# A change to a kernel

A Trainium2 kernel in raw Bass. Each change is traced through the code before it is run; then its result is given, and at the end why.

## The inputs

From the reference program:

~~~python
D_MODEL = 2048
BATCH = 1
SEQ = 512
DEPTH = 1
PLE_DIM = 256
D_CONV = D_MODEL // 2
CONV_K = 3
D_REC = D_MODEL // 2
HG_HEAD_DIM = 128
HG_HEADS = D_REC // HG_HEAD_DIM
HG_VDIM = D_REC // HG_HEADS
CHUNK = 64
EPS = 1e-6
LB_FLOOR = 1e-30
IN_SPLITS = [D_CONV, D_CONV, D_CONV, D_CONV,
             D_REC, D_REC, D_REC, D_REC,
             D_MODEL, D_MODEL]
IN_COLS = sum(IN_SPLITS)
ATTN_WIDTH = D_MODEL // 2
HEAD_DIM_ATTN = 128
N_HEADS_ATTN = ATTN_WIDTH // HEAD_DIM_ATTN
DILATION_PATTERNS = ((128, 1), (512, 4), (2048, 16))
RET_WIDTH = D_MODEL // 2
N_HEADS_RET = 4
RET_V_DIM = RET_WIDTH // N_HEADS_RET
RET_QK_DIM = RET_V_DIM // 2
RET_CHUNK = 128
MIX_WIDTH = ATTN_WIDTH + RET_WIDTH
IN_SPLIT_SIZES = (ATTN_WIDTH, ATTN_WIDTH, ATTN_WIDTH, ATTN_WIDTH,
                  N_HEADS_RET * RET_QK_DIM, N_HEADS_RET * RET_QK_DIM, RET_WIDTH, RET_WIDTH)
IN_PROJ_WIDTH = sum(IN_SPLIT_SIZES)
NORM_EPS = 1e-6
MASK_VALUE = -1e30
_drawn_inputs = setup_inputs
def setup_inputs(seed=0):
    out = dict(first_inputs(seed))
    for name, value in second_inputs(seed + 1).items():
        if name != "x":
            out[name + "_2"] = value
    return out
def setup_inputs(seed=0):
    import zlib
    import numpy as np
    out = dict(_drawn_inputs(seed))
    spreads = {}
    factors = {'norm_mix_g': 3.964,
     'hg_norm_g': 8.0,
     'ple_norm_g': 8.0,
     'final_norm_g': 2.703,
     'norm_gain_2': 8.0,
     'b_ada_2': 3.572,
     'final_gain_2': 2.844}
    for name, (base, spread) in spreads.items():
        noise = np.random.default_rng([zlib.crc32(name.encode()), seed]).standard_normal(out[name].shape)
        drawn = base * np.exp(spread * noise) if base else spread * noise
        out[name] = __import__('jax').numpy.asarray(drawn.astype(out[name].dtype))
    for name, factor in factors.items():
        out[name] = (out[name] * factor).astype(out[name].dtype)
    return out
~~~

## The kernel

This version passes the check below. Parts that the changes do not touch are left out, as marked.

~~~python
from collections import deque
import numpy as np
import concourse.bass as bass
from concourse import mybir
F32 = mybir.dt.float32
F32R = mybir.dt.float32r
F16 = mybir.dt.float16
U16 = mybir.dt.uint16
ALU = mybir.AluOpType
ACT = mybir.ActivationFunctionType
S = 512
D = 2048
# ... lines 13 to 17 left out
SIG = "sigmoid_and_others"
NRAW, NSPL = 4, 3
AHEAD = 2
NDENSE = 6
# ... lines 22 to 24 left out
for _n, _w in [("mix_g", 16), ("conv", 24), ("lb", 8), ("hg_g", 8), ("ple_g", 16), ("fin_g", 16),
               ("ng", 16), ("b_ada", 48), ("fg2", 16)]:
# ... lines 27 to 29 left out
class Signal:
    def __init__(self, nc, name, by=1):
        self.sem, self.by, self.n, self.at = nc.alloc_semaphore(name), by, 0, {}
    def step(self, *events):
        self.n += self.by
        for e in events:
            assert e not in self.at, e
            self.at[e] = self.n
        return self.by
class Engine:
    def __init__(self, e):
        self.e, self.met, self.table = e, {}, None
    def wait_ge(self, signal, value):
        if self.met.get(signal, 0) < value:
            self.e.wait_ge(signal.sem, value)
            self.met[signal] = value
    def use(self, table):
        if table != self.table:
            self.e.preload_act_table_set(table)
            self.table = table
# ... lines 50 to 79 left out
def idle(n):
    for _ in range(n):
        yield
class Turns:
    def __init__(self):
        self.chores, self.specials, self.pace, self.owed = deque(), deque(), 1.0, 0.0
# ... lines 86 to 104 left out
        self.part, self.n = part, 0
# ... lines 106 to 110 left out
def _plan():
    cg, bg, xa, za, q, fl, iv, og = [1024 * i for i in range(8)]
    ga, gb = 8192, 10240
    def add(name, w, row0, nk, col0):
        GROUPS.append((name, w, row0, nk, col0))
    for half in range(2):
        for name, c in (("fl", fl), ("q", q), ("iv", iv), ("cg", cg), ("xa", xa), ("bg", bg), ("za", za)):
            add((name, half), "w_in", 0, 16, c + 512 * half)
    for half in range(2):
# ... lines 120 to 127 left out
    for g in range(4):
        add(("gate", g), "w_gate", 0, 16, 512 * g)
# ... lines 130 to 137 left out
_plan()
NK = {name: nk for name, _, _, nk, _ in GROUPS}
FIRST = {}
UNITS = []
# ... lines 142 to 148 stand in the diff
KEPT = range(FIRST["out", 3], FIRST["out", 3] + NKEPT)
LASTU = range(FIRST["out", 3], len(UNITS))
KORDER = list(range(8, 16)) + list(range(8))
SEVEN = range(FIRST["ga", 0], FIRST["wa", 0])
PRODUCTS = ("11", "12", "s2", "s3", "s1", "s4", "22")
SLOT = {"11": 0, "12": 1, "22": 2, "s3": 3, "s1": 4, "s2": 5, "s4": 6}
FIRST_HALF, SECOND_HALF = slice(0, 256), slice(256, 512)
NADA = 7
YPLACE = [j // 2 + 4 * (j % 2) for j in range(8)]
ADA_ZONES = (28, 98)
SQUARES_AFTER = {112: (1, 4), 140: (4, 8), 168: (8, 12)}
def hi_upto(n, k):
    if n < 2:
        return k + 1
    return min(n + AHEAD if n or k else 0, len(UNITS) - 1) + 1
def lo_upto(n, k):
    return hi_upto(n, k) if n < 2 else min(hi_upto(n, k), n + AHEAD + k % 2)
def load_upto(n, k):
    return min(lo_upto(n, k) + NRAW, len(UNITS))
def feed_upto(k, nk, ahead):
    return min((k if k < 2 else k - k % 2 + 1) + 1 + ahead, nk)
def build(nc, xT, pT, vec, logits, cst, masks, ident, w_in, w_a, w_b, w_o, w_gate, w_proj,
          w_ada, crow, w_in2, w_out2, fg2row, out):
    weights = {"w_in": w_in, "w_a": w_a, "w_b": w_b, "w_o": w_o, "w_gate": w_gate, "w_proj": w_proj,
               "w_in2": w_in2, "w_out2": w_out2}
    T, A, V, G, Y = (Engine(e) for e in (nc.tensor, nc.scalar, nc.vector, nc.gpsimd, nc.sync))
    base = 16512
    def sb(name, shape, dt, at):
        return nc.alloc_sbuf_tensor_at(name, [128] + shape, dt, offset=base + at)
# ... lines 178 to 185 stand in the diff
    ONE0 = sb("ONE0", [128], F32, 73728 + 10 * 2048)
    IDN = sb("IDN", [128], F32, C0 + 512)
    MASK = sb("MASK", [8, 128], U16, C0 + 1024)
    VV = sb("V", [NVEC], F32, C0 + 3072)
    MOD = sb("MOD", [48], F32, C0 + 3072 + 4 * NVEC)
    SM = sb("SM", [96], F32, C0 + 3264 + 4 * NVEC)
    LOGI = sb("LOGI", [8], F32, C0 + 3648 + 4 * NVEC)
    W0 = C0 + 3680 + 4 * NVEC
# ... lines 194 to 200 left out
        return KEPT_L[:, m - KEPT[0]] if m in KEPT else WL[:, m % NSPL]
    WH7 = [sb(f"WH7_{u}", [7, 256], F32R, at) for u, at in enumerate((W0 + 80896, W0 + 24576, 16384))]
    WL7 = [sb(f"WL7_{u}", [7, 256], F32R, at) for u, at in enumerate((W0 + 92160, W0 + 73728, 23552))]
# ... lines 204 to 211 stand in the diff
        return SUMS[0 if n < 2 else (n + 1) % 2]
    def raw_blocks(m):
        return RAW[:, m % NRAW].rearrange("p a (b c) -> p (a b) c", c=256)
    def split_free(m):
        if m in SEVEN:
            n = m - SEVEN[0]
            if n < 2:
                return [(xlo, ("t2", 7))]
            return [(dense, ("unit", m - 3 if n > 2 else SEVEN[0] - 1))]
        if m - SEVEN[-1] in (1, 2, 3):
            return [(dense, ("unit", SEVEN[-2])), (lo, SEVEN[-1])]
        if m in KEPT:
            return [(xlo, ("y", KORDER[-1])), (side, ("ao", 7))]
        if m in LASTU:
            return [(dense, ("unit", KEPT[0] - 1))]
        return [(dense, ("unit", m - NSPL))] * (m >= NSPL)
# ... lines 228 to 234 left out
    bank = [nc.alloc_psum_tensor(f"bank{i}", [128, 512], F32) for i in range(8)]
    dense = Signal(nc, "dense_matmuls")
    side = Signal(nc, "side_matmuls")
    hi = Signal(nc, "weights_hi")
    lo = Signal(nc, "weights_lo")
    xhi = Signal(nc, "operand_hi")
    xlo = Signal(nc, "operand_lo")
    ev_a = Signal(nc, "bank_read_by_act")
    ev_d = Signal(nc, "bank_read_by_dve")
# ... lines 244 to 246 left out
    raw = [Signal(nc, f"raw{i}", 16) for i in range(NRAW)]
# ... lines 248 to 263 left out
    held = {b: None for b in range(8)}
    banks = {}
    shared = [False]
    def take(n, low, high):
        got = [b for b in age if shared[0] or low <= b < high][:n]
        for b in got:
            age.remove(b)
            age.append(b)
        return got
    def special_bank(key, by, event):
        b = take(1, NDENSE, 8)[0]
        banks[key] = b
        was, held[b] = held[b], (by, event)
        return bank[b], was
    def free_by(name):
        return ev_a if name[0] in ("iv", "cg", "proj", "gate", "kr", "vr", "qa", "ka", "va") else ev_d
    pe_turns, act_turns, dve_turns, sp_turns = Turns(), Turns(), Turns(), Turns()
    def pe_dense(name, xh, xl, ready, swap=False, kmap=None, fed=False, cols=slice(0, 512)):
        nk = NK[name]
        mine = take(4, 0, NDENSE)
        banks[name] = mine
        gone = [held[b] for b in mine]
        for i, b in enumerate(mine):
            held[b] = (free_by(name), (name, i))
        for k in range(nk):
# ... lines 289 to 296 left out
            for q, i, parts in work:
# ... lines 298 to 306 left out
                for j in parts:
# ... lines 308 to 318 left out
                    ins = nc.tensor.matmul(bank[b][:, cols], l, r[:, cols], start=first, stop=final)
                    done = [(name, i)] * (j == 2 and q == nk - 1)
# ... lines 321 to 326 left out
    made = {"hi": 0, "lo": 0, "load": 0}
    def act_dense(name, feed=None, ahead=2):
        for k in range(NK[name]):
            n = FIRST[name] + k // 2
            while made["hi"] < hi_upto(n, k):
                m = made["hi"]
                made["hi"] += 1
                if m == 0:
                    yield from feed.upto(1)
                    A.wait_ge(ld["w0"], (yield ld["w0"], 0))
                    nc.scalar.copy(WH[:, 0, 0], RAW[:, 0, 0]).then_inc(hi.sem, hi.step("first"))
                    A.wait_ge(raw[0], (yield raw[0], 0))
                    nc.scalar.copy(WH[:, 0, 1], RAW[:, 0, 1]).then_inc(hi.sem, hi.step(0))
                    continue
                A.wait_ge(raw[m % NRAW], (yield raw[m % NRAW], m))
                for signal, event in split_free(m):
                    A.wait_ge(signal, (yield signal, event))
# ... lines 344 to 350 stand in the diff
                    A.wait_ge(dve, (yield dve, ("gated_weights", m)))
                nc.scalar.copy(high_of(m), RAW[:, m % NRAW]).then_inc(hi.sem, hi.step(m))
            if feed:
                yield from feed.upto(feed_upto(k, NK[name], ahead))
# ... lines 355 to 360 stand in the diff
            while made["lo"] < lo_upto(n, k):
                m = made["lo"]
                made["lo"] += 1
                if m == 0:
                    yield from feed.upto(1)
                    for k2, event in ((0, "first"), (1, 0)):
                        V.wait_ge(hi, (yield hi, event))
                        nc.vector.tensor_tensor(WL[:, 0, k2], RAW[:, 0, k2], WH[:, 0, k2].bitcast(F32), ALU.subtract
                                                ).then_inc(lo.sem, lo.step(event))
                    continue
                if m in SEVEN:
# ... lines 372 to 379 stand in the diff
                    nc.vector.tensor_tensor(WL7[u][:, 0:3], raw_blocks(m)[:, 0:3], WH7[u][:, 0:3].bitcast(F32),
                                            ALU.subtract).then_inc(lo.sem, lo.step(("plain", m)))
                    V.wait_ge(hi, (yield hi, m))
                    nc.vector.tensor_tensor(WL7[u][:, 3:7], sums_of(m)[:, :, :], WH7[u][:, 3:7].bitcast(F32),
                                            ALU.subtract).then_inc(lo.sem, lo.step(m))
                    continue
# ... lines 386 to 388 left out
                nc.vector.tensor_tensor(low_of(m), RAW[:, m % NRAW], high_of(m).bitcast(F32),
                                        ALU.subtract).then_inc(lo.sem, lo.step(m))
                if m + 1 in LASTU:
                    V.wait_ge(raw[(m + 1) % NRAW], (yield raw[(m + 1) % NRAW], m + 1))
                    V.wait_ge(ld["gate"], (yield ld["gate"], 1))
                    nc.vector.tensor_tensor(RAW[:, (m + 1) % NRAW], RAW[:, (m + 1) % NRAW], GB[:, :], ALU.mult
                                            ).then_inc(dve.sem, dve.step(("gated_weights", m + 1)))
                if 0 <= m - FIRST["qr", 0] < 8:
                    yield from shift_dve(m)
            if feed:
                yield from feed.upto(feed_upto(k, NK[name], ahead))
# ... lines 400 to 405 stand in the diff
            row, col = RAW[:, m % NRAW, k2], MOD[:, k:k + 1]
            if k == 0:
                V.wait_ge(dve, (yield dve, "mod"))
                nc.vector.tensor_scalar(BQ[:, :], row, col, None, ALU.mult).then_inc(dve.sem, dve.step(("bq", 0)))
            else:
                V.wait_ge(dve, (yield dve, ("bq", k - 1)))
                nc.vector.scalar_tensor_tensor(out=BQ[:, :], in0=row, scalar=col, in1=BQ[:, :], op0=ALU.mult,
                                               op1=ALU.add).then_inc(dve.sem, dve.step(("bq", k)))
    def load_unit():
        m = made["load"]
        made["load"] += 1
        w, row, col = UNITS[m]
        if m >= NRAW:
            Y.wait_ge(lo, (yield lo, m - NRAW))
            if 0 <= m - NRAW - FIRST["qr", 0] < 8:
# ... lines 421 to 430 stand in the diff
                          ).then_inc(raw[m % NRAW].sem, raw[m % NRAW].step(m))
    def sp_dense(name):
        for k in range(NK[name]):
            n = FIRST[name] + k // 2
            while made["load"] < load_upto(n, k):
                yield from load_unit()
# ... lines 437 to 488 stand in the diff
                                ).then_inc(ev_d.sem, ev_d.step(at["s2"]))
        nc.vector.tensor_tensor(quarter(out, 0, 0), quarter(out, 0, 0), product["12"], ALU.add
                                ).then_inc(ev_d.sem, ev_d.step(at["12"]))
# ... lines 492 to 498 stand in the diff
        nc.vector.tensor_tensor(quarter(out, 1, 1), quarter(out, 1, 0), product["s1"], ALU.add
                                ).then_inc(ev_d.sem, ev_d.step(at["s1"]))
        V.wait_ge(dense, (yield dense, at["s4"]))
        nc.vector.tensor_tensor(quarter(out, 0, 1), product["s4"], quarter(out, 0, 1), ALU.subtract
                                ).then_inc(ev_d.sem, ev_d.step(at["s4"]))
# ... lines 504 to 529 stand in the diff
        V.wait_ge(dve, (yield dve, ("o", 7)))
        V.wait_ge(o_turned, (yield o_turned, 7))
        V.wait_ge(o_turned2, (yield o_turned2, 7))
        def split(k):
            if k == 0:
                V.wait_ge(ya_spilled, (yield ya_spilled, 0))
            V.wait_ge(xhi, (yield xhi, ("t", k)))
            nc.vector.tensor_tensor(TXL[:, :, k], HF[k % 2][:, 3:6], TXH[:, :, k].bitcast(F32), ALU.subtract
                                    ).then_inc(xlo.sem, xlo.step(("t", k)))
        def split_second(k):
            V.wait_ge(xhi, (yield xhi, ("t2", k)))
            nc.vector.tensor_tensor(XL[:, k, SECOND_HALF], T2[:, k], XH[:, k, SECOND_HALF].bitcast(F32),
                                    ALU.subtract).then_inc(xlo.sem, xlo.step(("t2", k)))
        for u in range(8):
            t = HF[u % 2]
            if u > 1:
                V.wait_ge(xlo, (yield xlo, ("t", u - 2)))
            nc.vector.tensor_tensor(t[:, 0:4].rearrange("p (a b) c -> p a (b c)", a=2),
                                    XH[:, u:u + 9:8].bitcast(F32), XL[:, u:u + 9:8].bitcast(F32), ALU.add
# ... lines 549 to 554 left out
            nc.vector.tensor_tensor(T2[:, u], t[:, 3], t[:, 4], ALU.subtract).then_inc(dve.sem, dve.step(("t2", u)))
# ... lines 556 to 569 left out
    def token_sums_act():
        yield from idle(7)
        A.wait_ge(dve, (yield dve, ("o", 7)))
        def split_second(k):
            A.wait_ge(dense, (yield dense, ("unit", FIRST["og", 1] + k // 2)))
            nc.scalar.copy(XH[:, k, SECOND_HALF], T2[:, k]).then_inc(xhi.sem, xhi.step(("t2", k)))
        for u in range(8):
# ... lines 577 to 580 left out
            nc.scalar.copy(TXH[:, :, u], HF[u % 2][:, 3:6]).then_inc(xhi.sem, xhi.step(("t", u)))
# ... lines 582 to 586 left out
            yield
        yield from split_second(7)
    def weight_sums_dve(m):
        blocks, sums = raw_blocks(m), sums_of(m)
# ... lines 591 to 608 stand in the diff
            ins.then_inc(side.sem, side.step(event))
    def ones_sum2(out, high, low, event):
        nc.tensor.matmul(out[:, :], ONES_R[:, :], high, start=True, stop=False)
        nc.tensor.matmul(out[:, :], ONES_R[:, :], low, start=False, stop=True
                         ).then_inc(side.sem, side.step(event))
    def rsqrt_act(key, m, y):
        A.use(LNEXP)
# ... lines 616 to 649 left out
    VN = sb("VN", [4, 512], F32, W0 + 24576)
    O = sb("O", [8, 512], F32, W0 + 32768)
    YA = sb("YA", [8, 512], F32, W0 + 49152)
# ... lines 653 to 658 left out
    AT = sb("AT", [512], F32, W0 + 86272)
    KT = sb("KT", [3, 128], F32, W0 + 88320)
    ST = sb("ST", [3, 128], F32, W0 + 89856)
# ... lines 662 to 665 left out
    ATD = AT[:, :].rearrange("p (c x) -> p c x", x=128)
    CH = [slice(128 * c, 128 * c + 128) for c in range(4)]
# ... lines 668 to 672 left out
                                 ).then_inc(xhi.sem, xhi.step(("raw", k)))
# ... lines 674 to 693 left out
                op0=ALU.mult, op1=ALU.subtract).then_inc(xlo.sem, xlo.step(("raw", k)))
# ... lines 695 to 877 left out
    QUERIES = XX[:, 1]
# ... lines 879 to 882 left out
    def hgrn_pe(i, hh):
        half = hh // 4
# ... lines 885 to 902 left out
        def within_tiles(lev, b, at):
            h = 1 << (lev - 1)
            T.wait_ge(dve, (yield dve, ("xl", hh, lev)))
            for n in range(16):
# ... lines 907 to 909 left out
                ins = nc.tensor.matmul(b[y:y + 32, c].rearrange("p (n x) -> p n x", x=h), t,
# ... lines 911 to 919 left out
        def across_halves(b):
            T.wait_ge(dve, (yield dve, ("xl", hh, 7)))
            x = level_rows(7)
            for n in range(8):
                c, p = n // 2, n % 2
                ins = tile_product(b, 64 * (c % 2) + 32 * p, 64 + 64 * (c // 2),
                                   x[:, 64 * n - 32 * p:64 * n - 32 * p + 32], x[:, 128 * c + 64:128 * c + 128])
            return ins
        def chunk_sums(b):
# ... lines 929 to 932 left out
            for c in range(3):
                ins = nc.tensor.matmul(b[:, CH[c]], KT[:, c], VN[:, c, 128 * i:128 * i + 128], start=True, stop=True)
            ins.then_inc(side.sem, side.step(("sums", hh)))
# ... lines 936 to 940 left out
        ins = yield from within_tiles(3, b, 256)
# ... lines 942 to 949 left out
        ins = yield from across_halves(b)
# ... lines 951 to 963 left out
        for c in range(4):
            ins = nc.tensor.matmul(b[:, CH[c]], AT[:, CH[c]], VN[:, c, 128 * i:128 * i + 128],
                                   start=True, stop=c == 0)
            if c:
                ins = nc.tensor.matmul(b[:, CH[c]], QUERIES[:, CH[c]], ST[:, c - 1], start=False, stop=True)
# ... lines 969 to 973 left out
        half = hh // 4
# ... lines 975 to 1023 left out
    def hgrn_dve(i, hh):
        half = hh // 4
        lf, kk, q, r = LF[:, i], KK[:, i], Q[:, i], RR[:, :]
        def take_diagonal():
# ... lines 1028 to 1034 left out
            for y in range(0, 128, 32):
# ... lines 1036 to 1038 left out
                ins = nc.vector.copy_predicated(ATD[rows, :, rows], msk, src)
            ins.then_inc(dve.sem, dve.step(("take", hh, 0)))
        def take_pairs():
# ... lines 1042 to 1044 left out
            for y in range(0, 128, 32):
# ... lines 1046 to 1048 left out
                ins = nc.vector.copy_predicated(ATD[rows, :, y + 1:y + 32:2], msk, src)
            ins.then_inc(dve.sem, dve.step(("take", hh, 1)))
        def take_within(lev):
            h = 1 << (lev - 1)
            at = 256 if lev in (3, 5) else 0
# ... lines 1054 to 1058 left out
                                      ).then_inc(dve.sem, dve.step(("take", hh, lev)))
        def take_across(lev):
# ... lines 1061 to 1064 left out
            for odd in range(2):
                for p in range(2):
                    if lev == 6:
                        y, rows, cols, at = 64 * p + 32 * odd, slice(64 * p, 64 * p + 32), 64 * p + 32, 0
                    else:
                        y, rows, cols, at = 64 * odd + 32 * p, slice(32 * p, 32 * p + 32), 64, 64
                    src = b[y:y + 32, at:at + 2 * w].rearrange("p (c t) -> p c t", c=2)
                    dst = ATD[rows, odd::2, cols:cols + w]
                    ins = nc.vector.tensor_copy(dst, src)
            ins.then_inc(dve.sem, dve.step(("take", hh, lev)))
# ... lines 1075 to 1193 left out
    YH = sb("YH", [8, 512], F32R, W0)
    YL = sb("YL", [8, 512], F32R, W0 + 16384)
# ... lines 1196 to 1204 left out
    gates_dram = nc.dram_tensor("gates_dram", [128, 32, 512], F32, kind="Internal").ap()
# ... lines 1206 to 1252 left out
    def split_act(tag, dst, src, made_by, gone=None, place=None):
        for k in place or range(len(made_by)):
            A.wait_ge(made_by[k][0], (yield made_by[k]))
            if gone:
                A.wait_ge(gone[k][0], (yield gone[k]))
            nc.scalar.copy(dst[:, k], src[:, k]).then_inc(xhi.sem, xhi.step((tag, k)))
            yield
    def split_dve(tag, dst, src, high, n, gone=None, place=None):
        for k in place or range(n):
            V.wait_ge(xhi, (yield xhi, (tag, k)))
            if gone:
                V.wait_ge(gone[k][0], (yield gone[k]))
            nc.vector.tensor_tensor(dst[:, k], src[:, k], high[:, k].bitcast(F32), ALU.subtract
# ... lines 1266 to 1272 stand in the diff
    M_MADE = [(dve, ("m", j)) for j in range(16)]
    def load_c(q):
        nc.gpsimd.dma_start(c_row(q), crow[:, 512 * q:512 * q + 512].partition_broadcast(128)
# ... lines 1276 to 1283 left out
    def load_ada(n):
        if n >= NADA:
            G.wait_ge(dve, (yield dve, ("ada", n - NADA)))
        if n >= ADA_ZONES[0]:
            G.wait_ge(xlo, (yield xlo, ("o", 7)))
        if n >= ADA_ZONES[1]:
            G.wait_ge(dense, (yield dense, (("wa", 3), 3)))
        nc.gpsimd.dma_start(ada_row(n), w_ada[n]).then_inc(ada_loaded(n).sem, ada_loaded(n).step(n))
    def squares_pool(first, last):
# ... lines 1293 to 1364 left out
    BQ = sb("BQ", [512], F32, W0 + 98688)
# ... lines 1366 to 1448 left out
    def rows_of(feed, n):
        for i in range(1, n + 1):
            yield from feed.upto(i)
            yield
# ... lines 1453 to 1472 left out
    YY = sb("Y", [16, 512], F32, W0 + 32768)
# ... lines 1474 to 1482 left out
    KR = [sb("KR0", [4, 512], F32R, W0 + 16384), sb("KR1", [4, 512], F32R, W0)]
    VAR = [sb("VR0", [4, 512], F32R, W0 + 24576), sb("VR1", [4, 512], F32R, W0 + 8192)]
    TR = sb("TR", [4, 512], F32R, W0 + 81408)
# ... lines 1486 to 1537 left out
    def three(b, high, low, right_high, right_low, start=True, stop=True):
        nc.tensor.matmul(b, high, right_high, start=start, stop=False)
        nc.tensor.matmul(b, high, right_low, start=False, stop=False)
        return nc.tensor.matmul(b, low, right_high, start=False, stop=stop)
# ... lines 1542 to 1545 left out
    def retention_pe(r, left):
# ... lines 1547 to 1557 left out
        for u in range(2):
# ... lines 1559 to 1562 left out
            for c in range(4):
                T.wait_ge(act, (yield act, ("rph", r, c)))
                T.wait_ge(dve, (yield dve, ("rpl", r, c)))
                ins = three(b[:, :], TR[:, 2 + u, 128 * c:128 * c + 128],
# ... lines 1567 to 1674 left out
        half, j = h // 4, h % 4
# ... lines 1676 to 1691 left out
    def values_pe(h):
        half, j = h // 4, h % 4
# ... lines 1694 to 1699 left out
        for c in range(4):
            ins = three(b[:, :], KR[half][:, j, 128 * c:128 * c + 128],
# ... lines 1702 to 1763 left out
    def attention_dve(h, left):
# ... lines 1765 to 1779 left out
        def sums(i):
# ... lines 1781 to 1896 left out
        turns = pe_turns
# ... lines 1898 to 1903 left out
        for half in range(2):
# ... lines 1905 to 1942 left out
        for half in range(2):
# ... lines 1944 to 1948 left out
        for half in range(2):
# ... lines 1950 to 1974 left out
    def second_norm_pe():
# ... lines 1976 to 1992 left out
        for i in range(4):
            t = slice(128 * i, 128 * i + 128)
            ins = nc.tensor.matmul(b[:, t], BQ[:, t], ONES, start=True, stop=True)
        ins.then_inc(side.sem, side.step("bias"))
        yield
    def late_dense_pe():
        b, was = special_bank("late", dve, ("o1", 3))
        T.wait_ge(was[0], (yield was))
        for q in range(16):
# ... lines 2002 to 2005 left out
            ins = nc.tensor.matmul(b[:, :], XH[:, kk, LATE], wl, start=False, stop=q == 15)
# ... lines 2007 to 2019 left out
    def late_norm_pe():
# ... lines 2021 to 2025 left out
        for g in range(3):
# ... lines 2027 to 2030 left out
            for n in range(4):
                ins = nc.tensor.transpose(b[:, CH[n]], X3[:, 4 * g + n, LATE], IDN[:, :])
            ins.then_inc(side.sem, side.step(("turned", g)))
    def act_program():
        turns = act_turns
# ... lines 2036 to 2040 left out
        for half in range(2):
# ... lines 2042 to 2059 left out
            for i in range(4):
                A.wait_ge(dense, (yield dense, (("iv", half), i)))
                nc.scalar.copy(VN[:, i], bank[banks["iv", half][i]][:, :]
                               ).then_inc(ev_a.sem, ev_a.step((("iv", half), i)))
# ... lines 2064 to 2066 left out
            for i in range(4):
                A.wait_ge(dense, (yield dense, (("cg", half), i)))
                A.wait_ge(dve, (yield dve, ("lf", half, 3)))
                nc.scalar.copy(CGB[:, i, 2:], bank[banks["cg", half][i]][:, :]
                               ).then_inc(ev_a.sem, ev_a.step((("cg", half), i)))
# ... lines 2072 to 2075 left out
        turns.chores.append(token_sums_act())
        yield from act_dense(("og", 0))
        yield from silu_act(("og", 0), SILU_BEFORE)
        yield from act_dense(("og", 1))
        yield from turns.finish(turns.specials)
        yield from silu_act(("og", 1), SILU_BEFORE)
        ya_feed = Feed(split_act("ya", YH, YA, YA_MADE, place=YPLACE))
# ... lines 2083 to 2093 stand in the diff
            if g == 1:
                turns.chores.append(rows_of(Feed(split_act("o", XH, O, O_MADE, GATES_GONE)), 8))
            yield from act_dense(("wa", g), None if g else ya_feed, 4)
        m_feed = Feed(split_act("m", XH, M, M_MADE, O_GONE))
        for g in range(4):
            if g == 3:
                turns.chores.append(rows_of(m_feed, 16))
# ... lines 2101 to 2103 left out
        for g in range(4):
            turns.pace = 1.8 if g else 1.2
            yield from act_dense(("wo", g), None if g else m_feed)
            if g == 0:
                A.wait_ge(ld["p"], (yield ld["p"], 0))
                A.wait_ge(dve, (yield dve, ("ada", ADA_ZONES[1] - 1)))
                A.wait_ge(xlo, (yield xlo, ("o", 7)))
# ... lines 2111 to 2127 left out
        turns.pace = 1.0
# ... lines 2129 to 2152 left out
                                     ).then_inc(ev_a.sem, ev_a.step((("gate", g), i)))
# ... lines 2154 to 2186 left out
        for half in range(2):
# ... lines 2188 to 2197 left out
        for half in range(2):
# ... lines 2199 to 2292 left out
                             ).then_inc(act.sem, act.step("s3"))
# ... lines 2294 to 2420 left out
    def dve_program():
        turns = dve_turns
# ... lines 2423 to 2429 left out
        for half in range(2):
# ... lines 2431 to 2454 left out
            turns.chores.append(conv_dve(half))
            yield from dve_dense(("bg", half))
            yield from turns.finish(turns.chores)
# ... lines 2458 to 2466 left out
        turns.chores.append(token_sums_dve())
# ... lines 2468 to 2470 left out
        yield from turns.finish(turns.specials)
        yield from silu_dve(("og", 1), [O[:, 4 + i] for i in range(4)])
        ya_feed = Feed(split_dve("ya", YL, YA, YH, 8, YL_GONE, YPLACE))
# ... lines 2474 to 2483 stand in the diff
            if g == 1:
                turns.chores.append(rows_of(Feed(split_dve("o", XL, O, XH, 8)), 8))
            yield from dve_dense(("wa", g), None if g else ya_feed, 4)
# ... lines 2487 to 2491 left out
        m_feed = Feed(split_dve("m", XL, M, XH, 16))
        for g in range(4):
            if g == 3:
                turns.chores.append(rows_of(m_feed, 16))
# ... lines 2496 to 2527 left out
        turns.pace = 1.0
# ... lines 2529 to 2572 left out
        for half in range(2):
# ... lines 2574 to 2578 left out
        for half in range(2):
# ... lines 2580 to 2606 left out
        for g in range(4):
            yield from dve_dense(("out", g), y_feed["dve"])
            for i in range(4):
# ... lines 2610 to 2612 left out
                if g < 3:
                    ins = nc.vector.scalar_tensor_tensor(
                        out=X3[:, j], in0=bank[banks["out", g][i]][:, :], scalar=MOD[:, 32 + j:33 + j],
                        in1=X3[:, j], op0=ALU.mult, op1=ALU.add)
                else:
                    ins = nc.vector.tensor_tensor(X3[:, j, EARLY], X3[:, j, EARLY], bank[banks["out", g][i]][:, EARLY],
                                                  ALU.add)
                ins.then_inc(ev_d.sem, ev_d.step((("out", g), i)))
        yield from turns.finish(turns.specials)
        yield from to_end(last_norms_dve())
    def pool_program():
        G.wait_ge(dense, (yield dense, (("fl", 0), 3)))
        nc.gpsimd.memset(AT[:, :], 0.0).then_inc(pool.sem, pool.step("at0"))
        nc.gpsimd.memset(CGB[:, :, 0:2], 0.0).then_inc(pool.sem, pool.step("pad"))
        for hh in range(8):
            if hh:
                G.wait_ge(act, (yield act, ("low", hh - 1, 8)))
                nc.gpsimd.memset(RR[:, :], 0.0).then_inc(pool.sem, pool.step(("r", hh)))
                yield from turn_keys(G, nc.gpsimd, hh - 1, keys_turned2, BLOCKS[8:])
                yield from turn_head(G, nc.gpsimd, hh - 1, o_turned2, BLOCKS[8:])
            else:
# ... lines 2634 to 2639 stand in the diff
                G.wait_ge(act, (yield act, ("sq2u", u, j)))
                if j > 1:
                    G.wait_ge(pool, (yield pool, ("acc2u", u, j - 1)))
# ... lines 2643 to 2645 left out
        G.wait_ge(spilled, (yield spilled, 15))
        G.wait_ge(xlo, (yield xlo, ("h2", 15)))
# ... lines 2648 to 2651 left out
        for j in range(1, 12):
            G.wait_ge(act, (yield act, ("sq3", j)))
            if j == 1:
                nc.gpsimd.memset(EPS1, EPS).then_inc(pool.sem, pool.step("eps"))
            else:
                G.wait_ge(pool, (yield pool, ("acc3", j - 1)))
# ... lines 2658 to 2664 left out
    def sp():
        turns = sp_turns
# ... lines 2667 to 2669 left out
        def load_half(k, signal):
            w, row, col = UNITS[0]
# ... lines 2672 to 2682 left out
        for half in range(2):
# ... lines 2684 to 2691 left out
        def spill_ya():
            yield from idle(4)
            Y.wait_ge(dve, (yield dve, ("silu", ("za", 1), 3)))
            nc.sync.dma_start(ya_dram, YA[:, :, :]).then_inc(ya_spilled.sem, ya_spilled.step(0))
            yield
        def spill_heads():
            yield from idle(2)
            Y.wait_ge(dve, (yield dve, ("silu", ("og", 1), 3)))
            nc.sync.dma_start(o_dram, O[:, :, :]).then_inc(o_spilled.sem, o_spilled.step(0))
            yield
        turns.chores.append(spill_ya())
        yield from sp_dense(("og", 0))
# ... lines 2704 to 2713 stand in the diff
        def reload_rest():
            yield
# ... lines 2716 to 2722 stand in the diff
            Y.wait_ge(xlo, (yield xlo, ("ya", YPLACE[7])))
            for g in range(1, 4):
                load_gate(ld[f"sga{g}"], 0, M[:, 4 * g:4 * g + 4], g)
                yield from idle(4)
        def next_gate(g):
            yield
            if g:
                Y.wait_ge(ev_d, (yield ev_d, (("wb", g - 1), 3)))
            else:
                Y.wait_ge(dve, (yield dve, ("ada", ADA_ZONES[0] - 1)))
            load_gate(ld["sgb"], g, SG[:, :, :], 4 + g)
            yield
        turns.chores.append(spill_heads())
        for name in ("ga", "gb"):
            for g in range(4):
                if name == "gb" and g == 3:
                    turns.chores.append(reload_ya())
                    turns.chores.append(reload_rest())
                yield from sp_dense((name, g))
        turns.pace = 1.4
# ... lines 2743 to 2762 left out
        turns.pace = 1.2
        yield from sp_dense(("wo", 0))
        yield from turns.finish(turns.chores)
        turns.pace = 1.8
# ... lines 2767 to 2769 left out
        turns.pace = 1.0
# ... lines 2771 to 2795 left out
                              ).then_inc(ld["gate"].sem, ld["gate"].step(j))
# ... lines 2797 to 2844 left out
~~~

## The check

Each version is built for the chip and then run in the instruction-level simulator with its race detector on. The run must end, and the outputs must be finite and agree with the reference within bounds. A version can fail by a data race, a semaphore race, a deadlock, NaN or inf, wrong values, a read of memory that it has not written, or a refusal by the build. The simulator fills memory that was never written with NaN and refuses most reads of bytes that still belong to an earlier tile.

## Change 1, to the kernel above

~~~diff
--- before.py
+++ after.py
@@ -142,7 +142,10 @@
 for _name, _w, _r, _nk, _c in GROUPS:
     FIRST[_name] = len(UNITS)
     for _k in range(0, _nk, 2):
-        _row = _r + (_k + 8) % 16 * 128 if _name[0] == "out" else _r + _k * (64 if _name[0] in ("ga", "gb") else 128)
+        if _name[0] in ("ga", "gb"):
+            UNITS.append((_w, _k % 8 * 128, _c + 256 * (_k // 8)))
+            continue
+        _row = _r + (_k + 8) % 16 * 128 if _name[0] == "out" else _r + _k * 128
         UNITS.append((_w, _row, _c))
 EARLY, LATE = slice(0, 384), slice(384, 512)
 NKEPT = 5
@@ -178,8 +181,8 @@
     RAW = sb("RAW", [NRAW, 2, 512], F32, 0)
     WH = sb("WH", [NSPL, 2, 512], F32R, 16384)
     WL = sb("WL", [NSPL, 2, 512], F32R, 28672)
-    XH = sb("XH", [16, 512], F32R, 40960)
-    XL = sb("XL", [16, 512], F32R, 73728)
+    XHL = sb("XHL", [2, 16, 512], F32R, 40960)
+    XH, XL = XHL[:, 0], XHL[:, 1]
     C0 = 106496
     ONES_R = sb("ONES_R", [128], F32R, C0)
     ONES = ONES_R[:, :].bitcast(F32)
@@ -204,8 +207,8 @@
     SUMS = [sb(f"SUMS{u}", [4, 256], F32, at) for u, at in enumerate((W0 + 88064, 30720))]
     HF = [sb(f"HF{u}", [6, 256], F32, at) for u, at in enumerate((W0 + 81920, W0 + 24576))]
     T2 = sb("T2", [8, 256], F32, W0 + 73728)
-    TXH = sb("TXH", [3, 8, 256], F32R, W0)
-    TXL = sb("TXL", [3, 8, 256], F32R, W0 + 49152)
+    TXHL = sb("TXHL", [2, 12288], F32R, W0)
+    TXH, TXL = (TXHL[:, part, 0:6144].rearrange("p (s u c) -> p s u c", s=3, u=8) for part in range(2))
     OUT7 = [sb(f"OUT7_{u}", [4, 512], F32, W0 + 32768 + 8192 * u) for u in range(2)]
     def sums_of(m):
         n = m - SEVEN[0]
@@ -344,7 +347,8 @@
                 if m in SEVEN:
                     u = (m - SEVEN[0]) % 3
                     nc.scalar.copy(WH7[u][:, 0:3], raw_blocks(m)[:, 0:3]).then_inc(hi.sem, hi.step(("plain", m)))
-                    A.wait_ge(dve, (yield dve, ("s4", m)))
+                    by = dve if m - SEVEN[0] < 3 else pool
+                    A.wait_ge(by, (yield by, ("s4", m)))
                     nc.scalar.copy(WH7[u][:, 3:7], sums_of(m)[:, :, :]).then_inc(hi.sem, hi.step(m))
                     continue
                 if m in LASTU:
@@ -355,6 +359,10 @@
             if name[0] == "z" and k == 15:
                 act_turns.rest(2)
             yield from act_turns.after_step()
+            if name[0] in ("ga", "gb") and k % 8 == 7:
+                part = (name, k // 8)
+                yield from seven_out_act(part)
+                act_turns.specials.append(seven_gate_act(part))
     def dve_dense(name, feed=None, ahead=2):
         for k in range(NK[name]):
             n = FIRST[name] + k // 2
@@ -372,8 +380,6 @@
                     u = (m - SEVEN[0]) % 3
                     if m - SEVEN[0] < 3:
                         yield from weight_sums_dve(m)
-                    if m - SEVEN[0] > 1 and m + 1 in SEVEN:
-                        yield from weight_sums_dve(m + 1)
                     V.wait_ge(hi, (yield hi, ("plain", m)))
                     for signal, event in split_free(m):
                         V.wait_ge(signal, (yield signal, event))
@@ -400,6 +406,10 @@
             if name[0] == "z" and k == 15:
                 dve_turns.rest(2)
             yield from dve_turns.after_step()
+            if name[0] in ("ga", "gb") and k % 8 == 7:
+                part = (name, k // 8)
+                yield from seven_out_dve(part)
+                dve_turns.specials.append(seven_fold_dve(part))
     def shift_dve(m):
         for k2 in range(2):
             k = 2 * (m - FIRST["qr", 0]) + k2
@@ -421,10 +431,10 @@
                 Y.wait_ge(dve, (yield dve, ("bq", 2 * (m - NRAW - FIRST["qr", 0]) + 1)))
         if m in SEVEN:
             s = raw[m % NRAW]
-            nc.sync.dma_start(raw_blocks(m)[:, 0:4:3], weights[w][row:row + 128, col:col + 512]
-                              .rearrange("p (b c) -> p b c", c=256)).then_inc(s.sem, s.step())
-            nc.sync.dma_start(raw_blocks(m)[:, 1:3], weights[w][row + 1024:row + 1152, col:col + 512]
-                              .rearrange("p (b c) -> p b c", c=256)).then_inc(s.sem, s.step(m))
+            for block, r, c in ((0, row, col), (3, row, col + 128), (1, row + 1024, col), (2, row + 1024, col + 128)):
+                nc.sync.dma_start(raw_blocks(m)[:, block].rearrange("p (q c) -> p q c", q=2),
+                                  weights[w][r:r + 256, c:c + 128].rearrange("(q p) c -> p q c", p=128)
+                                  ).then_inc(s.sem, s.step(*([m] if block == 2 else [])))
             return
         nc.sync.dma_start(RAW[:, m % NRAW], weights[w][row:row + 256, col:col + 512]
                           .rearrange("(k p) n -> p k n", p=128)
@@ -437,52 +447,53 @@
             if name[0] == "z" and k == 15:
                 sp_turns.rest(2)
             yield from sp_turns.after_step()
-    def token_block(which, u):
-        return {"11": (XH[:, u, FIRST_HALF], XL[:, u, FIRST_HALF]),
-                "12": (XH[:, u + 8, FIRST_HALF], XL[:, u + 8, FIRST_HALF]),
-                "s4": (XH[:, u + 8, SECOND_HALF], XL[:, u + 8, SECOND_HALF]),
-                "s2": (XH[:, u, SECOND_HALF], XL[:, u, SECOND_HALF]),
-                "22": (TXH[:, 0, u], TXL[:, 0, u]),
-                "s1": (TXH[:, 1, u], TXL[:, 1, u]),
-                "s3": (TXH[:, 2, u], TXL[:, 2, u])}[which]
+    def token_pair(which, u):
+        row, half = {"11": (u, FIRST_HALF), "12": (u + 8, FIRST_HALF), "s4": (u + 8, SECOND_HALF),
+                     "s2": (u, SECOND_HALF), "22": (u, None), "s1": (8 + u, None), "s3": (16 + u, None)}[which]
+        return XHL[:, :, row, half] if half else TXHL[:, :, 256 * row:256 * row + 256]
     def seven_pe(name):
-        mine = take(7, 0, 8)
-        banks[name] = mine
-        gone = [held[b] for b in mine]
-        for i, b in enumerate(mine):
-            held[b] = (ev_d if i else ev_a, (name, i))
         for u in range(8):
-            n = FIRST[name] + u
+            if u % 4 == 0:
+                part = (name, u // 4)
+                mine = take(7, 0, 8)
+                banks[part] = mine
+                gone = [held[b] for b in mine]
+                for i, b in enumerate(mine):
+                    held[b] = (ev_d if i else ev_a, (part, i))
+            n, v = FIRST[name] + u, u % 4
             w = (n - SEVEN[0]) % 3
-            T.wait_ge(xhi, (yield xhi, ("t2", u)))
-            T.wait_ge(xlo, (yield xlo, ("t2", u)))
+            T.wait_ge(xhi, (yield xhi, ("t2", 2 * v + 1)))
+            T.wait_ge(xlo, (yield xlo, ("t2", 2 * v + 1)))
             for i, which in enumerate(PRODUCTS):
-                right_high, right_low = token_block(which, u)
                 made_by = ("plain", n) if SLOT[which] < 3 else n
                 T.wait_ge(hi, (yield hi, made_by))
                 T.wait_ge(lo, (yield lo, made_by))
-                if u == 0 and gone[i]:
+                if v == 0 and gone[i]:
                     T.wait_ge(gone[i][0], (yield gone[i]))
-                for j in range(2):
-                    b = bank[mine[i]][:, 256 * j:256 * j + 256]
-                    left_high = WH7[w][:, SLOT[which], 128 * j:128 * j + 128]
-                    left_low = WL7[w][:, SLOT[which], 128 * j:128 * j + 128]
-                    nc.tensor.matmul(b, left_high, right_high, start=u == 0 and j == 0, stop=False, skip_group_check=True)
-                    nc.tensor.matmul(b, left_high, right_low, start=False, stop=False, skip_group_check=True)
-                    ins = nc.tensor.matmul(b, left_low, right_high, start=False, stop=u == 7, skip_group_check=True)
-                done = [(name, i)] * (u == 7) + [("unit", n)] * (i == 6)
+                whole = bank[mine[i]][:, :].rearrange("p (a t) -> p a t", a=2)
+                for q in range(2):
+                    pair = token_pair(which, 2 * v + q)
+                    left_high = WH7[w][:, SLOT[which], 128 * q:128 * q + 128]
+                    left_low = WL7[w][:, SLOT[which], 128 * q:128 * q + 128]
+                    nc.tensor.matmul(whole, left_high, pair, start=v == 0 and q == 0, stop=False, skip_group_check=True)
+                    ins = nc.tensor.matmul(bank[mine[i]][:, 256:512], left_low, pair[:, 0], start=False,
+                                           stop=v == 3 and q == 1, skip_group_check=True)
+                done = [(part, i)] * (v == 3) + [("unit", n)] * (i == 6)
                 if done:
                     ins.then_inc(dense.sem, dense.step(*done))
                 if i in (3, 6):
                     yield from pe_turns.after_step()
-    def gate_index(name):
-        return name[1] + 4 * (name[0] == "gb")
+    def gate_index(part):
+        (name, g), h = part
+        return 2 * (g + 4 * (name == "gb")) + h
+    def out_of(part):
+        return OUT7[gate_index(part) % 2]
     def quarter(out, half, tokens):
-        return out[:, 2 * half:2 * half + 2, 256 * tokens:256 * tokens + 256]
-    def seven_out_dve(name):
-        out = OUT7[gate_index(name) % 2]
-        product = {which: bank[banks[name][i]][:, :].rearrange("p (j t) -> p j t", j=2) for i, which in enumerate(PRODUCTS)}
-        at = {which: (name, i) for i, which in enumerate(PRODUCTS)}
+        return out[:, 2 * half + tokens]
+    def seven_out_dve(part):
+        out = out_of(part)
+        product = {which: bank[banks[part][i]][:, :] for i, which in enumerate(PRODUCTS)}
+        at = {which: (part, i) for i, which in enumerate(PRODUCTS)}
         V.wait_ge(ev_a, (yield ev_a, at["11"]))
         V.wait_ge(dense, (yield dense, at["s2"]))
         nc.vector.tensor_tensor(quarter(out, 1, 0), product["s2"], quarter(out, 0, 0), ALU.subtract
@@ -492,7 +503,7 @@
         V.wait_ge(dense, (yield dense, at["s1"]))
         V.wait_ge(ev_d, (yield ev_d, at["s2"]))
         nc.vector.tensor_tensor(quarter(out, 0, 1), quarter(out, 1, 0), product["s1"], ALU.add
-                                ).then_inc(ev_d.sem, ev_d.step((name, "u4")))
+                                ).then_inc(ev_d.sem, ev_d.step((part, "u4")))
         nc.vector.tensor_tensor(quarter(out, 1, 0), quarter(out, 1, 0), product["s3"], ALU.subtract
                                 ).then_inc(ev_d.sem, ev_d.step(at["s3"]))
         V.wait_ge(ev_d, (yield ev_d, at["s3"]))
@@ -504,26 +515,30 @@
         V.wait_ge(dense, (yield dense, at["22"]))
         nc.vector.tensor_tensor(quarter(out, 1, 0), quarter(out, 1, 0), product["22"], ALU.subtract
                                 ).then_inc(ev_d.sem, ev_d.step(at["22"]))
-    def seven_out_act(name):
-        out, n = OUT7[gate_index(name) % 2], gate_index(name)
-        A.wait_ge(dense, (yield dense, (name, 0)))
+    def seven_fold_dve(part):
+        out = out_of(part)
+        V.wait_ge(ev_d, (yield ev_d, (part, PRODUCTS.index("22"))))
+        nc.vector.tensor_tensor(out[:, :, FIRST_HALF], out[:, :, FIRST_HALF], out[:, :, SECOND_HALF], ALU.add
+                                ).then_inc(dve.sem, dve.step(("fold", part)))
+        yield
+    def seven_out_act(part):
+        out, n = out_of(part), gate_index(part)
+        A.wait_ge(dense, (yield dense, (part, 0)))
         if n < 2:
             A.wait_ge(o_spilled, (yield o_spilled, 0))
         else:
             A.wait_ge(gates_spilled[n % 2], (yield gates_spilled[n % 2], n - 2))
-        nc.scalar.copy(quarter(out, 0, 0), bank[banks[name][0]][:, :].rearrange("p (j t) -> p j t", j=2)
-                       ).then_inc(ev_a.sem, ev_a.step((name, 0)))
-    def seven_gate_act(name):
-        out, n = OUT7[gate_index(name) % 2], gate_index(name)
-        yield
-        for half, last in enumerate(("s4", "22")):
-            A.wait_ge(ev_d, (yield ev_d, (name, PRODUCTS.index(last))))
-            A.use(SIG)
-            nc.scalar.activation(out[:, 2 * half:2 * half + 2], out[:, 2 * half:2 * half + 2], ACT.Sigmoid
-                                 ).then_inc(act.sem, act.step(("gate", n, half)))
-            yield
-        A.wait_ge(act, (yield act, ("gate", n, 1)))
-        nc.scalar.dma_start(gates_dram[:, 4 * n:4 * n + 4], out[:, :, :]
+        nc.scalar.copy(quarter(out, 0, 0), bank[banks[part][0]][:, :]).then_inc(ev_a.sem, ev_a.step((part, 0)))
+    def seven_gate_act(part):
+        out, n = out_of(part), gate_index(part)
+        yield
+        A.wait_ge(dve, (yield dve, ("fold", part)))
+        A.use(SIG)
+        nc.scalar.activation(out[:, :, FIRST_HALF], out[:, :, FIRST_HALF], ACT.Sigmoid
+                             ).then_inc(act.sem, act.step(("gate", n)))
+        yield
+        A.wait_ge(act, (yield act, ("gate", n)))
+        nc.scalar.dma_start(gates_dram[:, 2 * n:2 * n + 2].rearrange("p a (b t) -> p (a b) t", b=2), out[:, :, FIRST_HALF]
                             ).then_inc(gates_spilled[n % 2].sem, gates_spilled[n % 2].step(n))
     def token_sums_dve():
         yield from idle(7)
@@ -591,18 +606,26 @@
         V.wait_ge(raw[m % NRAW], (yield raw[m % NRAW], m))
         if m - SEVEN[0] == 2:
             V.wait_ge(dense, (yield dense, ("unit", SEVEN[0] - 1)))
-        elif m - SEVEN[0] in (0, 1):
+        else:
             V.wait_ge(xlo, (yield xlo, ("t", 7)))
             if m != SEVEN[0]:
                 V.wait_ge(lo, (yield lo, m - 1))
-        else:
-            V.wait_ge(lo, (yield lo, m - 2))
         nc.vector.tensor_tensor(sums[:, 0:2], blocks[:, 0:3:2], blocks[:, 3:4].broadcast_to([128, 2, 256]), ALU.add
                                 ).then_inc(dve.sem, dve.step(("s13", m)))
         V.wait_ge(dve, (yield dve, ("s13", m)))
         nc.vector.tensor_tensor(sums[:, 2], sums[:, 1], blocks[:, 0], ALU.add).then_inc(dve.sem, dve.step(("s2", m)))
         V.wait_ge(dve, (yield dve, ("s2", m)))
         nc.vector.tensor_tensor(sums[:, 3], blocks[:, 1], sums[:, 2], ALU.add).then_inc(dve.sem, dve.step(("s4", m)))
+    def weight_sums_pool(m):
+        blocks, sums = raw_blocks(m), sums_of(m)
+        G.wait_ge(raw[m % NRAW], (yield raw[m % NRAW], m))
+        G.wait_ge(lo, (yield lo, m - 2))
+        nc.gpsimd.tensor_tensor(sums[:, 0:2], blocks[:, 0:3:2], blocks[:, 3:4].broadcast_to([128, 2, 256]), ALU.add
+                                ).then_inc(pool.sem, pool.step(("s13", m)))
+        G.wait_ge(pool, (yield pool, ("s13", m)))
+        nc.gpsimd.tensor_tensor(sums[:, 2], sums[:, 1], blocks[:, 0], ALU.add).then_inc(pool.sem, pool.step(("s2", m)))
+        G.wait_ge(pool, (yield pool, ("s2", m)))
+        nc.gpsimd.tensor_tensor(sums[:, 3], blocks[:, 1], sums[:, 2], ALU.add).then_inc(pool.sem, pool.step(("s4", m)))
     def ones_sum(out, src, event=None, start=True, stop=True):
         ins = nc.tensor.matmul(out[:, :], ONES, src, start=start, stop=stop)
         if event:
@@ -1266,7 +1289,7 @@
                                     ).then_inc(xlo.sem, xlo.step((tag, k)))
             yield
     YA_MADE = [(ld[f"ya{j % 4}"], 0) for j in range(8)]
-    YL_GONE = [(dense, ("unit", FIRST["gb", 3] + 2 * (j % 4) + 1 if j < 4 else SEVEN[-3])) for j in range(8)]
+    YL_GONE = [(dense, ("unit", FIRST["gb", 3] + 4 + j if j < 4 else SEVEN[-3])) for j in range(8)]
     O_MADE = [(ld["o"], 0)] * 8
     GATES_GONE = [(dense, ("unit", SEVEN[-1]))] * 8
     O_GONE = [(dense, ("unit", FIRST["wb", 3] + j // 2)) for j in range(8)] + GATES_GONE
@@ -2083,11 +2106,9 @@
         for name in ("ga", "gb"):
             for g in range(4):
                 if name == "gb" and g == 3:
-                    turns.chores.append(idle(9))
-                    turns.chores.append(rows_of(ya_feed, 4))
+                    turns.chores.append(idle(13))
+                    turns.chores.append(rows_of(ya_feed, 2))
                 yield from act_dense((name, g))
-                yield from seven_out_act((name, g))
-                turns.specials.append(seven_gate_act((name, g)))
         turns.specials.append(ada_act())
         turns.pace = 1.4
         for g in range(4):
@@ -2474,10 +2495,9 @@
         for name in ("ga", "gb"):
             for g in range(4):
                 if name == "gb" and g == 3:
-                    turns.chores.append(idle(9))
-                    turns.chores.append(rows_of(ya_feed, 4))
+                    turns.chores.append(idle(13))
+                    turns.chores.append(rows_of(ya_feed, 2))
                 yield from dve_dense((name, g))
-                yield from seven_out_dve((name, g))
         turns.specials.append(ada_dve())
         turns.pace = 1.4
         for g in range(4):
@@ -2634,6 +2654,8 @@
                 nc.gpsimd.memset(RR[:, :], 0.0).then_inc(pool.sem, pool.step(("r", hh)))
         yield from turn_keys(G, nc.gpsimd, 7, keys_turned2, BLOCKS[8:])
         yield from turn_head(G, nc.gpsimd, 7, o_turned2, BLOCKS[8:])
+        for m in SEVEN[3:]:
+            yield from weight_sums_pool(m)
         yield from ada_pool()
         for j in range(1, 12):
             for u in range(2):
@@ -2704,10 +2726,11 @@
         yield from sp_dense(("og", 1))
         yield from turns.finish(turns.specials)
         def reload_ya():
+            yield from idle(9)
             for k in range(4):
-                yield from idle(3)
-                Y.wait_ge(dense, (yield dense, ("unit", FIRST["gb", 3] + 2 * k + 1)))
+                Y.wait_ge(dense, (yield dense, ("unit", FIRST["gb", 3] + 4 + k)))
                 nc.sync.dma_start(YA[:, k:k + 5:4], ya_dram[:, 2 * k:2 * k + 2]).then_inc(ld[f"ya{k}"].sem, ld[f"ya{k}"].step(0))
+                yield
                 yield
         def load_gate(signal, event, dst, n):
             nc.sync.dma_start(dst, gates_dram[:, 4 * n:4 * n + 4]).then_inc(signal.sem, signal.step(event))
@@ -2716,7 +2739,7 @@
             Y.wait_ge(xlo, (yield xlo, ("ya", YPLACE[6])))
             load_gate(ld["sga0"], 0, M[:, 0:4], 0)
             yield
-            for n in (6, 7):
+            for n in (14, 15):
                 Y.wait_ge(gates_spilled[n % 2], (yield gates_spilled[n % 2], n))
             nc.sync.dma_start(O[:, :, :], o_dram).then_inc(ld["o"].sem, ld["o"].step(0))
             yield from idle(4)
~~~

### Trace

1. The hunks in order.
- UNITS: ga/gb units get row `_k % 8 * 128`, column `_c + 256 * (_k // 8)`.
- XHL joins XH and XL; TXHL joins TXH and TXL.
- act_dense: ("s4", m) comes from `pool` after the third unit; out and gate run per part.
- dve_dense: the look-ahead sums go; out and fold run per part.
- load_unit: four DMAs per SEVEN unit on `raw[m % 4]`.
- seven_pe: seven banks per four units, paired operands.
- seven_out, seven_fold_dve, seven_gate_act: OUT7, gates_dram, `gates_spilled`.
- weight_sums_pool: RAW, SUMS, `pool`.
- YL_GONE, chores, pool_program, reload_ya, reload_rest: new unit and gate numbers.

2. Aliases. XHL spans 40960 to 106496 with part 1 at 40960 + 32768 = 73728, the old XL. TXHL part 1 starts at 12288·4 = W0+49152, the old TXL. `token_pair` rows u, 8+u, 16+u times 256 equal s·2048 + u·256 for s = 0, 1, 2. The pair strides are 8192 and 12288 elements, inside the partition row and under the 32768 limit that the Trainium skill gives on the page "SBUF — State Buffer". Writers use the same views, so the names agree.

3. Do weights meet the right tokens? `_k` = 0 gives (0, c), `_k` = 6 gives (768, c), `_k` = 8 gives (0, c+256), `_k` = 14 gives (768, c+256). Blocks 0 and 3 hold the upper rows, left and right; blocks 1 and 2 the rows +1024, the same roles as before with 128 columns each. Column range 128q of a block holds rows 256v + 128q, chunk 2v+q, which is the index in `token_pair(which, 2 * v + q)`. `s.step(m)` sits on the last of four DMAs, so the wait value includes all 64 increments. The next DMAs on that slot follow `Y.wait_ge(lo, m - NRAW)`, so no foreign increment fills the count.

4. Accumulation. At v=0, q=0 the matmul on `whole` has start set and writes all 512 columns, one bank. Columns 0:256 collect high·high; 256:512 collect high·low plus `left_low` × `pair[:, 0]`. No later matmul of the part sets start, so the bits stay set and all add, as the Trainium skill states on "PSUM — Partial Sum Buffer". The fold adds SECOND_HALF onto FIRST_HALF, giving the three old terms.

5. Banks. `take(7, 0, 8)` at u=0 and u=4: the second part gets the spare bank, then the first six of the previous part. Each is guarded by `gone[i]` at v=0, for the banks of a previous part an ev_a or ev_d event that seven_out steps for every i. `product` reads `banks[part]` before any yield; at k=7 DVE has already made lo of unit FIRST+5, whose `split_free` needed dense unit FIRST+2, and at k=15 unit FIRST+6, so the key exists.

6. Gate layout. Part n = 2(g + 4·gb) + h writes rows 2n and 2n+1 as (half, tokens). For ga 0, h=1: rows 2, 3 hold columns c+256 and c+384. For gb 3, h=1: n=15, rows 30, 31. `load_gate` row 4n'+j thus still holds columns 128j of group n'.

7. OUT7 reuse. Could part n+2 overwrite a buffer in use? The chain is ev_d "22" → fold → `A.wait_ge(dve, ("fold", part))` → sigmoid → `A.wait_ge(act, ("gate", n))` → DMA → `gates_spilled[n % 2]` at n, waited in seven_out_act(n+2). DVE's writes follow `V.wait_ge(ev_a, at["11"])`. The "22" count is the last ev_d step of the part. The reload of O waits for 14 and 15, the last spill in each buffer.

8. GpSimd sums. All operands are fp32 in SBUF, no PSUM; each dependent add waits on `pool`. `sums_of`: n=0,1 → SUMS0, 2 → SUMS1, 3 → SUMS0, 4 → SUMS1, 63 → SUMS0. n=3 waits lo of n=1, the last reader of SUMS0, which itself waited hi of n=1; n=4 waits lo of n=2; n=63 waits lo of 61. DVE reads the sums after `V.wait_ge(hi, m)`, and ACT made hi m after `pool` ("s4", m). RAW reload waits lo m, downstream of the same chain. The removed DVE branch carried only `lo, m - 2`, which moved with it.

9. YA, YH, YL against the last readers. YA[k] is W0+49152+2048k, TXL[0] chunks 2k, 2k+1; YA[k+4] is TXL[1], same chunks. Their last reader is v=k of the second part, unit FIRST+4+k, the new wait in reload_ya. YH[k] and YH[k+4] cover TXH[0] and TXH[1] likewise and follow `ld["ya{k}"]`. YL[j], j<4, is TXH[2] chunks 2j, 2j+1: unit FIRST+4+j. YL[4:8] covers WH7[1] at W0+24576; SEVEN has 64 units and n=61 = SEVEN[-3] is the last with n%3 = 1. Every range is covered.

10. A cycle of waits? At k=7 ACT has issued hi up to FIRST+5 and waits for (part, 0) in unit FIRST+3, whose inputs are made. Hi FIRST+5 needs pool, which needs only lo FIRST+3 and its load. PE unit FIRST+4 then gets its `gone` events. At k=8 ACT issues hi FIRST+6 before any turn; the gate yields once and then waits for the fold, which depends only on instructions DVE has issued. `Turns.after_step` is left out; at one step per k the three gate steps end well before seven_out_act(n+2), sixteen steps later. In gb 3, SP waits for units FIRST+4 to +7 from about step 10, with loads four units ahead of lo. ACT and DVE touch places 0 and 4 after step 13, needing units FIRST+4 and +5, while hi and lo of unit +7 are issued at k=10 and k=11. `ada_pool` now starts after the sums; its printed consumers are appended after the gate loop, so nothing in the gate phase is seen to wait on it.

11. Weighing. No printed line leaves an access unordered, no index is off, and no wait points forward. The riskiest new access is the GpSimd write into SUMS, closed by `G.wait_ge(lo, (yield lo, m - 2))`; next is the YA reload over TXL, closed by the wait on unit `FIRST["gb", 3] + 4 + k`. What remains is the unprinted pacing in Turns and the builder's acceptance of the three-dimensional float32r moving operand, on which the Trainium skill does not say. The version is expected to pass.

Verdict before the run: it passes the check (chance of passing: 82 in 100).

### Result

The version passed the check. It also gave the right result on a Trainium2 chip.

## Why change 1 passed

A near version read memory that it had not written, or went out of bounds:

~~~text
RuntimeError: Attempt to read data for sbuf tensor XHL_81 (id: 38) accessed memory that's potentially conflicting with
  - XH_52 (line 180, 
~~~

From that version to this one:

~~~diff
--- before.py
+++ after.py
@@ -182,6 +182,6 @@
     WH = sb("WH", [NSPL, 2, 512], F32R, 16384)
     WL = sb("WL", [NSPL, 2, 512], F32R, 28672)
-    XH = sb("XH", [16, 512], F32R, 40960)
-    XL = sb("XL", [16, 512], F32R, 73728)
+    XHL = sb("XHL", [2, 16, 512], F32R, 40960)
+    XH, XL = XHL[:, 0], XHL[:, 1]
     C0 = 106496
     ONES_R = sb("ONES_R", [128], F32R, C0)
@@ -208,12 +208,10 @@
     HF = [sb(f"HF{u}", [6, 256], F32, at) for u, at in enumerate((W0 + 81920, W0 + 24576))]
     T2 = sb("T2", [8, 256], F32, W0 + 73728)
-    TXH = sb("TXH", [3, 8, 256], F32R, W0)
-    TXL = sb("TXL", [3, 8, 256], F32R, W0 + 49152)
+    TXHL = sb("TXHL", [2, 12288], F32R, W0)
+    TXH, TXL = (TXHL[:, part, 0:6144].rearrange("p (s u c) -> p s u c", s=3, u=8) for part in range(2))
     OUT7 = [sb(f"OUT7_{u}", [4, 512], F32, W0 + 32768 + 8192 * u) for u in range(2)]
     def sums_of(m):
         n = m - SEVEN[0]
         return SUMS[0 if n < 2 else (n + 1) % 2]
-    XHL = sb("XHL", [2, 16, 512], F32R, 40960)
-    TXHL = sb("TXHL", [2, 12288], F32R, W0)
     def raw_blocks(m):
         return RAW[:, m % NRAW].rearrange("p a (b c) -> p (a b) c", c=256)
~~~

The weakest place is the new operand of `seven_pe`: `token_pair` returns `XHL[:, :, row, half]` or a slice of `TXHL`, one access pattern spanning the high and low parts. That read is accepted only if the bytes were last written under the same tensor name.

The lines `XH, XL = XHL[:, 0], XHL[:, 1]` and the `TXH, TXL` views of `TXHL` secure this. Every writer, such as `nc.scalar.copy(XH[:, k, SECOND_HALF], T2[:, k])` and the subtract into `TXL[:, :, k]`, now writes through `XHL` or `TXHL`. The addresses are unchanged: 40960 + 32768 = 73728, and 12288·4 = 49152.

The near version kept `XH`, `XL`, `TXH` and `TXL` as tensors of their own and laid `XHL` and `TXHL` over them. The message shows the result: a read of `XHL_81` met bytes belonging to `XH_52`. The reader is likely the first matmul on `token_pair("11", 0)`; `TXHL` would likely have failed next (not run).

The rule comes from the check and the message, not from a skill page: the simulator refuses most reads under one tensor of bytes last written under another. Before the change the matmuls read `XH` by its writers' name. The near version has the same addresses, so a chip would likely have read the right bytes (not run).

The trace in hindsight. The forecast was right. Step 2 decided it: "Writers use the same views, so the names agree", with 73728 and W0+49152 recounted as correct. Step 11 ranked the GpSimd sums as riskiest, while the near run failed on the alias of step 2.

Step 10 rested on left-out lines: `Turns.after_step`, the pacing of the gate steps, and the consumers of `ada_pool`. The result settles both doubts of step 11: the build accepted the three-dimensional float32r moving operand, the run ended without a cycle of waits, and the chip run gave the right result.

To carry over. When a change adds a tensor that spans the bytes of existing tensors so that one operand can read them together, check that the old names become views of the new tensor, so that each byte is written and read under one name.
